# A change to a kernel

A Trainium2 kernel in Tile for eight cores. Each change is traced through the code before it is run; then its result is given, and at the end why.

## The inputs

From the reference program:

~~~python
D_MODEL = 1024
BATCH = 1
SEQ = 256
DEPTH = 4
CTX_LEN = 256
GRID_W = 64
N_MIXERS = 3
EPS = 1e-6
NA_HEADS = 16
NA_HEAD_DIM = D_MODEL // NA_HEADS
NA_KH = 8
NA_KW = 16
NA_SCALE = NA_HEAD_DIM ** -0.5
RET_HEADS = 4
RET_QK_DIM = D_MODEL // RET_HEADS
RET_V_DIM = 2 * D_MODEL // RET_HEADS
RET_CHUNK = 128
ROPE_BASE = 10000.0
CONV_WIDTH = 31
FFN_HIDDEN = 2816
FFN_CONV_WIDTH = 3
N_NA_LAYERS = (DEPTH + 2) // 3
N_RET_LAYERS = (DEPTH + 1) // 3
N_CONV_LAYERS = DEPTH // 3
kernel_name = 'hybrid_na_retnet_conformer_dit'
F32 = jnp.float32
~~~

The reference program's inputs, by name, type and shape, before any split over the cores:

~~~text
x: bfloat16 [1, 256, 1024]
c: bfloat16 [1, 1024]
ctx: bfloat16 [1, 256, 1024]
c_ctx: bfloat16 [1024]
ada_w: bfloat16 [4, 1024, 6144]
ada_b: bfloat16 [4, 6144]
norm_mix: bfloat16 [4, 1024]
norm_ffn: bfloat16 [4, 1024]
na_w_qkv: bfloat16 [2, 1024, 3072]
na_w_o: bfloat16 [2, 1024, 1024]
na_q_gain: bfloat16 [2, 64]
na_k_gain: bfloat16 [2, 64]
na_rpb: bfloat16 [2, 16, 15, 31]
ret_w_q: bfloat16 [1, 1024, 1024]
ret_w_k: bfloat16 [1, 1024, 1024]
ret_w_v: bfloat16 [1, 1024, 2048]
ret_w_g: bfloat16 [1, 1024, 2048]
ret_w_o: bfloat16 [1, 2048, 1024]
ret_gn_gain: bfloat16 [1, 2048]
ret_decay_logit: bfloat16 [1, 2, 4]
cv_w_pw1: bfloat16 [1, 1024, 2048]
cv_b_pw1: bfloat16 [1, 2048]
cv_w_dw: bfloat16 [1, 31, 1024]
cv_b_dw: bfloat16 [1, 1024]
cv_ln_g: bfloat16 [1, 1024]
cv_ln_b: bfloat16 [1, 1024]
cv_w_pw2: bfloat16 [1, 1024, 1024]
cv_b_pw2: bfloat16 [1, 1024]
ffn_w_up: bfloat16 [4, 1024, 5632]
ffn_w_dw: bfloat16 [4, 3, 2816]
ffn_b_dw: bfloat16 [4, 2816]
ffn_w_down: bfloat16 [4, 2816, 1024]
~~~

## The kernel

This version passes the check below. Parts that the changes do not touch are left out, as marked.

~~~python
import numpy as np
import concourse.bass as bass
from concourse import mybir
BF = mybir.dt.bfloat16
FH = mybir.dt.float16
F32 = mybir.dt.float32
ACT = mybir.ActivationFunctionType
OP = mybir.AluOpType
AX = mybir.AxisListType
ALL = ("core_a", "core_b", "hbm")
PAIR = ("core_a", "core_b")
GROUPS = [list(range(8))]
EPS = 1e-6
HID = 352
MT = [(0, 128), (128, 128), (256, 96)]
def input_shard_spec():
    return {
        "x": (None, None, ALL), "c": (None, ALL), "ctx": (None, None, ALL), "c_ctx": (ALL,),
        "ada_w": (None, ALL, None),
        "norm_mix": (None, ALL), "norm_ffn": (None, ALL),
        "na_w_o": (None, None, ALL), "na_rpb": (None, ALL, None, None),
        "ret_w_q": (None, None, PAIR), "ret_w_k": (None, None, PAIR),
# ... lines 23 to 29 left out
    }
def MANUAL(E):
    return {E.PE, E.Pool, E.DVE, E.Activation}
def _tables():
# ... lines 34 to 56 left out
def kernel(tc, ins, outs):
    K(tc, ins, outs).run()
class K:
    def __init__(self, tc, ins, outs):
        self.tc, self.nc, self.ins, self.out = tc, tc.nc, ins, outs[0]
    def run(self):
        tc = self.tc
        with tc.sbuf_pool(name="cst", bufs=1) as self.cp, \
# ... lines 65 to 68 left out
            self.big = {s: [self.cp.tile([128, 8, 256], FH, name=f"big_{s}{b}") for b in range(2)] for s in "cx"}
            self.small = {s: [self.cp.tile([128, 8, 4], F32, name=f"small_{s}{b}") for b in range(2)] for s in "cx"}
            self.nbig = {"c": 0, "x": 0}
            self.nsmall = {"c": 0, "x": 0}
            self.adad = [self.cp.tile([128, 8, 12], F32, name=f"adad{l}") for l in range(4)]
            outsb = [t[:] for d in (self.big, self.small) for s in "cx" for t in d[s]] + [t[:] for t in self.adad]
            with tc.collective(replica_groups=GROUPS, shared_outs=outsb, sems=56) as self.cc:
                self.isem = 0
                self.body()
    def bcast(self, dst, src, **kw):
        sem = self.cc.sems[self.isem]
        self.isem += 1
        inc = self.cc.remote_dma_broadcast_einops(dst, src, remote_sem=sem, **kw)
        self.cc.wait_inc(sem, inc, acquire=[dst])
    def nextbig(self, s):
        t = self.big[s][self.nbig[s] % 2]
        self.nbig[s] += 1
        return t
    def gather(self, s, src):
        d = self.nextbig(s)
        v = d[:] if src.dtype == FH else d[:].bitcast(src.dtype)
        self.bcast(v, src, repeat="R p f -> S p R f")
        return v
    def gather_small(self, s, src, n):
        d = self.small[s][self.nsmall[s] % 2]
        self.nsmall[s] += 1
        self.bcast(d[:, :, 0:n], src, repeat="R p f -> S p R f")
        return d
    def load(self, dst, src):
        i = self.nc.sync.dma_start(out=dst, in_=src)
        if len(self.loads) >= 3:
            self.tc.add_manual_dep(i.ins, self.loads[-3].ins.name,
                                   mybir.DependencyInfo(mybir.DependencyClass.Sync, mybir.DependencyReason.DATA), reason="pace")
        self.loads.append(i)
        return i
    def body(self):
        nc, cp, ap, ins = self.nc, self.cp, self.ap, self.ins
# ... lines 106 to 113 left out
        cin = cp.tile([128, 2], BF, name="cin")
# ... lines 115 to 117 left out
        for s, n in (("c", "ctx"), ("x", "x")):
            xin[s] = cp.tile([128, 2, 128], BF, name=f"xin_{s}")
            nc.scalar.dma_start(out=xin[s][:], in_=ins[n][0, :, :].rearrange("(t p) d -> p t d", p=128))
        identf = cp.tile([128, 128], F32, name="identf")
        nc.scalar.dma_start(out=identf[:], in_=tb1[:, :])
        self.adaw = {}
        self.ada_load(0)
        NV = 69
        vin = cp.tile([NV, 128], BF, name="vin")
# ... lines 127 to 137 left out
        fin = cp.tile([16, HID], BF, name="fin")
        w.dma_start(out=fin[0:12, :], in_=ins["ffn_w_dw"][:, :, :].rearrange("l t c -> (l t) c"))
        w.dma_start(out=fin[12:16, :], in_=ins["ffn_b_dw"][:, :])
        gin = cp.tile([4, 128], BF, name="gin")
# ... lines 142 to 144 left out
        tb = cp.tile([128, 1024], F32, name="tbl")
        w.dma_start(out=tb[:, 0:256], in_=tb2[:, 0:256])
        raws = [self.bias_raw(j) for j in range(2)]
# ... lines 148 to 150 left out
        self.perc = cp.tile([128, 257], F32, name="perc")
        q.dma_start(out=self.perc[:], in_=tb3[:, :, :].rearrange("c p f -> p c f")[:, bass.ds(pid, 1), :])
        dl = cp.tile([128, 2], BF, name="dl")
        w.dma_start(out=dl[:], in_=bass.AP(tensor=self.ins["ret_decay_logit"], offset=0, ap=[[0, 128], [1, 2]]))
        self.identf = identf
        self.ident = cp.tile([128, 128], BF, name="ident")
        nc.vector.tensor_copy(out=self.ident[:], in_=identf[:])
        self.identh = cp.tile([128, 128], FH, name="identh")
        nc.vector.tensor_copy(out=self.identh[:], in_=identf[:])
        self.onecol = cp.tile([128, 1], BF, name="onecol")
        nc.vector.memset(self.onecol[:], 1.0)
        self.onecolf = cp.tile([128, 1], F32, name="onecolf")
        nc.vector.memset(self.onecolf[:], 1.0)
        self.mhalf = cp.tile([128, 4], F32, name="mhalf")
        nc.vector.memset(self.mhalf[:], -0.5)
        self.xs = {}
        for s in "cx":
            self.xs[s] = cp.tile([128, 256], F32, name=f"xs_{s}")
            p = self.pt.tile([128, 256], BF, name="ptp", tag="tp")
# ... lines 170 to 172 left out
        self.sc = cp.tile([128, 2], FH, name="sc")
        nc.scalar.activation(out=self.sc[:], in_=cin[:], func=ACT.Silu)
        self.mod, self.am = {}, {}
        rs0 = {s: self.norm_stats(s) for s in "cx"}
        p = self.pt.tile([128, 256], BF, name="ptp", tag="tp")
        nc.tensor.transpose(p[:, 0:NV], vin[:, :], self.ident[0:NV, 0:NV])
        self.vec = cp.tile([128, NV], F32, name="vec")
        nc.vector.tensor_copy(out=self.vec[:], in_=p[:, 0:NV])
        self.ada_fin(0, self.ada_mm(0))
        h = {t: self.norm_apply(t, 0, 0, rs0[t]) for t in "cx"}
        p = self.pt.tile([128, 256], BF, name="ptp", tag="tp")
        self.dw = cp.tile([128, 3, 16], F32, name="dw")
# ... lines 185 to 187 left out
        p = self.pt.tile([128, 256], BF, name="ptp", tag="tp")
        nc.tensor.transpose(p[:, 0:4], gin[:, :], self.ident[0:4, 0:4])
        g4 = cp.tile([128, 4], F32, name="g4")
        nc.vector.tensor_copy(out=g4[:], in_=p[:, 0:4])
        self.qkg = cp.tile([128, 2], F32, name="qkg")
        nc.vector.scalar_tensor_tensor(out=self.qkg[:], in0=g4[:, 0:2], scalar=0.125, in1=g4[:, 2:4], op0=OP.mult, op1=OP.mult)
        self.rev = cp.tile([128, 128], BF, name="rev")
# ... lines 195 to 198 left out
        for s in "cx":
            for m in range(3):
                t = cp.tile([128, 258], F32, name=f"upad_{s}{m}")
# ... lines 202 to 205 left out
        for s in "cx":
            t = self.cp.tile([128, 286], BF, name=f"cpad_{s}")
# ... lines 208 to 210 left out
        self.load_ffn(0)
        self.ada_load(1)
        self.load_ret()
        self.load_ffn(1)
        self.ada_load(2)
        self.load_conv()
        self.load_ffn(2)
        self.ada_load(3)
        self.load_na(1)
        self.load_ffn(3)
        self.flags = set()
        E = mybir.EngineType
        with self.tc.manual_schedule(engines=MANUAL(E)):
            self.merge({"c": self.stream("c", h["c"]), "x": self.stream("x", h["x"]), "f": self.filler(raws, dl)})
        p = self.pm.tile([128, 512], F32, name="pmm", tag="mm")
        for t in range(2):
            nc.tensor.transpose(p[:, t * 128:t * 128 + 128], self.xs["x"][:, t * 128:t * 128 + 128], identf[:])
        ob = ap.tile([128, 256], BF, name="ob")
        nc.vector.tensor_copy(out=ob[:], in_=p[:, 0:256])
        fin_ = self.gather("x", ob[:])
        for t in range(2):
            eng = nc.sync if t == 0 else nc.scalar
            eng.dma_start(out=self.out[0, t * 128:t * 128 + 128, :].rearrange("p (r c) -> p r c", r=8),
                          in_=fin_[:, :, t * 128:t * 128 + 128])
    def merge(self, gens):
        now = 0.0
        ready = {g: 0.0 for g in gens}
        ready["f"] = 0.0
        blocked = {}
        pend = dict(gens)
        while pend:
            cand = []
            for g in pend:
                need = blocked.get(g)
                if need and not need <= self.flags:
                    continue
                cand.append((max(ready[g], now) + (0.6 if g == "f" else 0.0), "cxf".index(g), g))
            if not cand:
                raise RuntimeError(f"stuck {blocked} {sorted(self.flags)}")
            g = min(cand)[2]
            now = max(now, ready[g])
            try:
                pe, wait, *need = next(pend[g])
            except StopIteration:
                del pend[g]
                continue
            blocked[g] = set(need)
            now += pe
            ready[g] = now + wait
    def stream(self, s, h):
        for l in range(4):
            if l in (0, 3):
                yield from self.na_s(s, l // 3, h)
                if l == 3 and s == "c":
                    return
            elif l == 1:
                yield from self.ret_s(s, h)
            else:
                yield from self.conv_s(s, h)
            h = yield from self.norm_s(s, l, 1)
            yield from self.ffn_s(s, l, h)
            if l < 3:
                h = yield from self.norm_s(s, l + 1, 0)
    def filler(self, raws, dl):
        for l in range(1, 4):
            yield 0.0, 0.0, f"ffn{l - 1}c"
            src = self.ada_mm(l)
            yield 2.5, 0.5
            self.ada_fin(l, src)
            self.flags.add(f"mod{l}")
            yield 0.0, 0.0
            if l == 1:
                self.build_bias(1, raws[1])
                yield 0.0, 1.0
                self.ret_masks(dl)
                self.flags.add("masks")
                yield 0.0, 1.0
                self.build_diag()
                self.flags.add("diag")
                yield 0.0, 1.0
    def ada_load(self, l):
        w = self.wp.tile([128, 6144], BF, name="adaw", tag="adaw", bufs=1)
        for i in range(4):
            self.load(w[:, i * 1536:i * 1536 + 1536], self.ins["ada_w"][l, :, i * 1536:i * 1536 + 1536])
        self.adaw[l] = w
    def ada(self, l):
        self.ada_fin(l, self.ada_mm(l))
    def ada_mm(self, l):
        nc, cp = self.nc, self.cp
        w = self.adaw[l]
        p = self.pm.tile([128, 512], F32, name="pmm", tag="mm")
        for t in range(48):
            nc.tensor.matmul(p[:, t * 2:t * 2 + 2], lhsT=w[:, t * 128:t * 128 + 128], rhs=self.sc[:], start=True, stop=True)
        src = self.ap.tile([128, 8, 6, 2], F32, name="adas", bufs=1)
        nc.vector.tensor_copy(out=src[:].rearrange("p s j v -> p j s v"),
                              in_=p[:, 0:96].rearrange("p (j s v) -> p j s v", j=6, s=8))
        return src
    def ada_fin(self, l, src):
        nc, cp = self.nc, self.cp
        d = self.adad[l]
        self.bcast(d[:], src[:].rearrange("p s j v -> p s (j v)"), rearrange="R p S f -> S p R f")
        mod = cp.tile([128, 6, 2], F32, name=f"mod{l}")
        nc.vector.tensor_reduce(out=mod[:].rearrange("p j v -> p (j v)"), in_=d[:].rearrange("p r f -> p f r"), axis=AX.X, op=OP.add)
        nc.vector.tensor_tensor(out=mod[:], in0=mod[:],
                                in1=self.vec[:, l * 6:l * 6 + 6].unsqueeze(2).to_broadcast([128, 6, 2]), op=OP.add)
        am = cp.tile([128, 2, 2], F32, name=f"am{l}")
        for i, (sc, nv) in enumerate(((1, 24 + l), (4, 28 + l))):
            nc.vector.tensor_scalar(out=am[:, i, :], in0=mod[:, sc, :], scalar1=1.0, scalar2=self.vec[:, nv:nv + 1],
                                    op0=OP.add, op1=OP.mult)
        self.mod[l], self.am[l] = mod, am
    @staticmethod
    def v(s):
        return 0 if s == "x" else 1
    def norm(self, s, l, which):
        return self.norm_apply(s, l, which, self.norm_stats(s))
    def norms(self, st, l, which):
        rs = {s: self.norm_stats(s) for s in st}
        return {s: self.norm_apply(s, l, which, rs[s]) for s in st}
    def norm_s(self, s, l, which):
        yield 0.0, 0.9
        g = self.norm_parts(s)
        next(g)
        yield 0.05, 2.6, *([f"mod{l}"] if l and not which else [])
        pb = next(g)
        h = self.norm_apply(s, l, which, pb)
        yield 0.5, 3.6
        return h
    def norm_stats(self, s):
        g = self.norm_parts(s)
        next(g)
        return next(g)
    def norm_parts(self, s):
        nc, ap = self.nc, self.ap
        xs = self.xs[s]
        sq = ap.tile([128, 256], BF, name="sq", tag=f"sq{s}", bufs=1)
        nc.scalar.activation(out=sq[:], in_=xs[:], func=ACT.Square)
        p = self.pt.tile([128, 256], F32, name="ptp", tag="tp")
        for t in range(2):
            nc.tensor.matmul(p[:, t:t + 1], lhsT=sq[:, t * 128:t * 128 + 128], rhs=self.onecol[:], start=True, stop=True)
        ss = ap.tile([128, 2], F32, name="ss", tag=f"ss{s}")
        nc.vector.tensor_copy(out=ss[:], in_=p[:, 0:2])
        d = self.gather_small(s, ss[:], 2)
        yield None
        tot = ap.tile([128, 2], F32, name="tot", tag=f"tot{s}")
        nc.vector.tensor_reduce(out=tot[:], in_=d[:, :, 0:2].rearrange("p r f -> p f r"), axis=AX.X, op=OP.add)
        nc.vector.tensor_scalar(out=tot[:], in0=tot[:], scalar1=1.0 / 1024, scalar2=EPS, op0=OP.mult, op1=OP.add)
        rs = ap.tile([128, 2], F32, name="rs", tag=f"rs{s}")
        nc.gpsimd.tensor_tensor(out=rs[:], in0=tot[:], in1=self.mhalf[:, 0:2], op=OP.pow)
        pb = self.pt.tile([128, 256], F32, name="ptp", tag="tp")
        for t in range(2):
            nc.tensor.matmul(pb[:, t * 128:t * 128 + 128], lhsT=rs[:, t:t + 1].to_broadcast([128, 128]), rhs=self.identf[:],
                             start=True, stop=True)
        yield pb
    def norm_apply(self, s, l, which, pb):
        nc, ap = self.nc, self.ap
        xs, v = self.xs[s], self.v(s)
        tmp = ap.tile([128, 256], F32, name="ntmp", tag=f"ntmp{s}", bufs=1)
        nc.vector.scalar_tensor_tensor(out=tmp[:], in0=pb[:], scalar=self.am[l][:, which, v:v + 1], in1=xs[:],
                                       op0=OP.mult, op1=OP.mult)
        hs = ap.tile([128, 256], FH, name="hs", tag=f"hs{s}")
        nc.vector.tensor_scalar(out=hs[:], in0=tmp[:], scalar1=self.mod[l][:, 3 * which, v:v + 1], scalar2=None, op0=OP.add)
        return self.gather(s, hs[:])
    def residual(self, s, l, j, p):
        v = self.v(s)
        xs = self.xs[s]
        self.nc.vector.scalar_tensor_tensor(out=xs[:], in0=p, scalar=self.mod[l][:, j, v:v + 1], in1=xs[:],
                                            op0=OP.mult, op1=OP.add)
    def load_ffn(self, l):
        ins, pid = self.ins, self.pid
        wu = self.wp.tile([128, 8, 2 * HID], BF, name="wup", tag="wup", bufs=2)
        for hf in range(2):
            for j in range(2):
                self.load(wu[:, hf * 4:hf * 4 + 4, j * HID:j * HID + HID],
                          ins["ffn_w_up"][l, hf * 512:hf * 512 + 512, :].rearrange("(k p) c -> p k c", p=128)[:, :, bass.ds(pid * HID + j * 2816, HID)])
        wd = self.wp.tile([128, 3, 1024], BF, name="wdn", tag="wdn", bufs=2)
        self.load(wd[:, 0:2, :], ins["ffn_w_down"][l, 0:256, :].rearrange("(k p) c -> p k c", p=128))
        self.load(wd[0:96, 2, :], ins["ffn_w_down"][l, 256:352, :])
        if not hasattr(self, "wffn"):
            self.wffn = {}
        self.wffn[l] = (wu, wd)
    def ffn_s(self, s, l, h):
        nc, ap = self.nc, self.ap
        wu, wd = self.wffn[l]
        prod = ap.tile([128, 3, 256], BF, name="prod", tag=f"prod{s}", bufs=1)
        for m, (o, w) in enumerate(MT):
            p = self.pm.tile([128, 512], F32, name="pmm", tag="mm")
# ... lines 397 to 402 left out
            t = ap.tile([128, 256], F32, name="ct", tag="ct", bufs=3)
# ... lines 404 to 409 left out
            g = ap.tile([128, 256], F32, name="cg", tag="cg", bufs=3)
# ... lines 411 to 414 left out
        y = ap.tile([128, 8, 256], BF, name="ysb", tag=f"ysb{s}", bufs=1)
        for c2 in range(4):
            p = self.pm.tile([128, 512], F32, name="pmm", tag="mm")
# ... lines 418 to 425 left out
        d = self.nextbig(s)[:].bitcast(BF)
        self.bcast(d, y[:], rearrange="R p S f -> S p R f")
        yield 0.65, 3.2
        p = self.pm.tile([128, 512], F32, name="pmm", tag="mm")
# ... lines 430 to 433 left out
    def evac(self, out, in_, i):
        if i % 2 == 0:
            self.nc.vector.tensor_copy(out=out, in_=in_)
        else:
            self.nc.scalar.activation(out=out, in_=in_, func=ACT.Copy)
    def load_na(self, j):
        ins, pid = self.ins, self.pid
        wq = self.wp.tile([128, 8, 384], BF, name="wqkv", tag="wqkv", bufs=1)
        for i in range(3):
            self.load(wq[:, :, i * 128:i * 128 + 128],
                      ins["na_w_qkv"][j, :, :].rearrange("(k p) c -> p k c", p=128)[:, :, bass.ds(pid * 128 + i * 1024, 128)])
        wo = self.wp.tile([128, 8, 128], BF, name="wo", tag="wo", bufs=1)
        self.load(wo[:], ins["na_w_o"][j, :, :].rearrange("(k p) c -> p k c", p=128))
        self.wna = getattr(self, 'wna', {})
        self.wna[j] = (wq, wo)
    def bias_raw(self, j):
        nc = self.nc
        raw = self.ap.tile([128, 2, 6, 64], BF, name="braw", tag="hq", bufs=2)
        r = self.ins["na_rpb"]
        for h in range(2):
            for par in range(2):
                off = (j * 2 + h) * 465 + (7 - par - 2) * 31 - 48
                self.nc.sync.dma_start(out=raw[par * 64:par * 64 + 64, h, :, :],
                                       in_=bass.AP(tensor=r, offset=off, ap=[[1, 64], [31, 6], [1, 64]]))
        return raw
    def build_bias(self, j, raw):
        nc = self.nc
        b = self.cp.tile([128, 2, 6, 64], BF, name=f"bias{j}")
        m01 = self.tbl[:, 128:192].unsqueeze(1).to_broadcast([128, 12, 64])
        mneg = self.tbl[:, 192:256].unsqueeze(1).to_broadcast([128, 12, 64])
        rv = raw[:].rearrange("p h a b -> p (h a) b")
        nc.vector.tensor_tensor(out=rv, in0=rv, in1=m01, op=OP.mult)
        nc.vector.tensor_tensor(out=b[:].rearrange("p h a b -> p (h a) b"), in0=rv, in1=mneg, op=OP.add)
        self.bias[j] = b
    def na_s(self, s, j, h):
# ... lines 469 to 472 left out
        if s == "c":
            self.nak, self.nav = {}, {}
        qT = ap.tile([128, 256], FH, name="qT", tag=f"qT{s}", bufs=1)
        kT = ap.tile([128, 256], FH, name="kT", tag=f"kT{s}", bufs=1)
        vv = ap.tile([128, 2, 128], BF, name="vv", tag=f"vv{s}", bufs=1)
        self.nak[s], self.nav[s] = kT, vv
        sq = ap.tile([128, 2, 256], F32, name="qsq", tag="qsq", bufs=1)
        ms = ap.tile([128, 2, 4], F32, name="qms", tag=f"qms{s}", bufs=1)
        rs = ap.tile([128, 2, 4], F32, name="qrs", tag=f"qrs{s}", bufs=1)
        ps = []
        for t in range(2):
            p = self.pm.tile([128, 512], F32, name="pmm", tag="mm")
            ps.append(p)
            for k in range(8):
                nc.tensor.matmul(p[:, 0:384], lhsT=h[:, k, t * 128:t * 128 + 128], rhs=wq[:, k, :], start=(k == 0), stop=(k == 7))
            nc.scalar.activation(out=sq[:, t, :], in_=p[:, 0:256], func=ACT.Square, scale=0.125)
            nc.vector.tensor_reduce(out=ms[:, t, :], in_=sq[:, t, :].rearrange("p (g d) -> p g d", g=4), axis=AX.X, op=OP.add)
            nc.vector.tensor_scalar(out=ms[:, t, :], in0=ms[:, t, :], scalar1=EPS, scalar2=None, op0=OP.add)
            nc.gpsimd.tensor_tensor(out=rs[:, t, :], in0=ms[:, t, :], in1=self.mhalf[:], op=OP.pow)
            nc.scalar.activation(out=vv[:, t, :], in_=p[:, 256:384], func=ACT.Copy)
            yield 1.3, (1.0 if t else 0.0)
        for t in range(2):
            p = ps[t]
            qk = ap.tile([128, 256], FH, name="qkn", tag="rqT", bufs=2)
# ... lines 497 to 500 left out
            pp = self.pt.tile([128, 256], FH, name="ptp", tag="tp")
# ... lines 502 to 505 left out
            if t == 1:
                self.flags.add(f"nakv{j}{s}")
            yield 0.12, (0.6 if t else 0.3), *([f"nakv{j}c"] if t else [])
        if l == 3 and s == "c":
            return
        keys = ["x", "c"] if s == "x" else ["c"]
        nk = 256 * len(keys)
        PT = [ap.tile([128, 4, 256], FH, name="PT", tag=f"PT{hd}", bufs=1) for hd in range(2)]
        Ps = {}
        for hd in range(2):
            b0 = hd * 64
            for t in range(2):
                p = self.pm.tile([128, 512], F32, name="pmm", tag="mm")
                for ki, ks in enumerate(keys):
                    has_bias = ks == "x"
                    nc.tensor.matmul(p[:, ki * 256:ki * 256 + 256], lhsT=qT[b0:b0 + 64, t * 128:t * 128 + 128],
                                     rhs=self.nak[ks][b0:b0 + 64, :], start=True, stop=not has_bias)
                    if has_bias:
                        nc.tensor.matmul(p[:, ki * 256:ki * 256 + 256], lhsT=self.rev[:], rhs=bias[:, hd, 2 - 2 * t:6 - 2 * t, :].rearrange("p a b -> p (a b)"), start=False, stop=True)
                mx = ap.tile([128, 1], F32, name="mx", tag="mx", bufs=4)
                nc.vector.tensor_reduce(out=mx[:], in_=p[:, 0:nk], axis=AX.X, op=OP.max, negate=True)
                sm = ap.tile([128, 1], F32, name="sm", tag="sm", bufs=4)
                P = ap.tile([128, nk], FH, name="P", tag=f"P{s}", bufs=4)
                nc.scalar.activation(out=P[:, 0:nk], in_=p[:, 0:nk], func=ACT.Exp, bias=mx[:], scale=1.0, accum_out=sm[:])
                Ps[hd, t] = (P, sm)
                yield 0.35 if nk == 512 else 0.12, 0.0
        for hd in range(2):
            for t in range(2):
# ... lines 534 to 537 left out
                pp = self.pt.tile([128, 512], FH, name="ptp", tag="tp")
                for kt in range(nk // 128):
                    nc.tensor.transpose(pp[:, kt * 128:kt * 128 + 128], P[:, kt * 128:kt * 128 + 128], self.identh[:])
                self.evac(PT[hd][:, 0:nk // 128, t * 128:t * 128 + 128], pp[:, 0:nk].rearrange("p (a b) -> p a b", b=128), hd + t)
                yield 0.25 if nk == 512 else 0.12, 0.0
        yield 0.0, 0.7
        po = self.pm.tile([128, 512], F32, name="pmm", tag="mm")
        for hd in range(2):
            b0 = hd * 64
            for kt in range(nk // 128):
                nc.tensor.matmul(po[b0:b0 + 64, 0:256], lhsT=self.nav[keys[kt // 2]][:, kt % 2, b0:b0 + 64], rhs=PT[hd][:, kt, :],
                                 start=(kt == 0), stop=(kt == nk // 128 - 1))
        oT = ap.tile([128, 256], BF, name="oT", tag=f"oT{s}", bufs=1)
        nc.scalar.activation(out=oT[:], in_=po[:, 0:256], func=ACT.Copy)
        od = self.gather(s, oT[:])
        yield 0.9 if nk == 512 else 0.45, 3.2
        p = self.pm.tile([128, 512], F32, name="pmm", tag="mm")
# ... lines 555 to 558 left out
    def load_ret(self):
        ins = self.ins
        self.wret = {}
        for n, c in (("k", 256), ("q", 256), ("v", 512), ("g", 512)):
            w = self.wp.tile([128, 8, c], BF, name=f"wr{n}")
            for hf in range(c // 256):
                kk = 8 // (c // 256)
                self.load(w[:, hf * kk:hf * kk + kk, :], ins[f"ret_w_{n}"][0, hf * kk * 128:(hf + 1) * kk * 128, :].rearrange("(k p) c -> p k c", p=128))
            self.wret[n] = w
        w = self.wp.tile([128, 4, 1024], BF, name="wro")
        for hf in range(2):
            self.load(w[:, hf * 2:hf * 2 + 2, :], ins["ret_w_o"][0, hf * 256:hf * 256 + 256, :].rearrange("(k p) c -> p k c", p=128))
        self.wret["o"] = w
        self.gn = self.cp.tile([128, 512], BF, name="gn")
        self.load(self.gn[:], bass.AP(tensor=ins["ret_gn_gain"], offset=0, ap=[[0, 128], [1, 512]]))
    def ret_masks(self, dl):
        nc, cp, ap = self.nc, self.cp, self.ap
        g = nc.vector
        ng = cp.tile([128, 2], F32, name="lg_n")
        ab = cp.tile([128, 2], F32, name="lg_a")
        lg = cp.tile([128, 2], F32, name="lg")
        g.tensor_scalar(out=ng[:], in0=dl[:], scalar1=-1.0, scalar2=None, op0=OP.mult)
        nc.vector.tensor_tensor(out=ab[:], in0=ng[:], in1=dl[:], op=OP.min)
        nc.scalar.activation(out=ab[:], in_=ab[:], func=ACT.Exp)
        nc.scalar.activation(out=ab[:], in_=ab[:], func=ACT.Ln, bias=self.onecolf[:])
        g.tensor_scalar(out=ng[:], in0=dl[:], scalar1=0.0, scalar2=None, op0=OP.min)
        g.tensor_tensor(out=lg[:], in0=ng[:], in1=ab[:], op=OP.subtract)
        d = ap.tile([128, 256], F32, name="rd", tag="ct", bufs=3)
        e = ap.tile([128, 256], F32, name="re", tag="ct", bufs=3)
        t1 = ap.tile([128, 256], F32, name="rt1", tag="cg", bufs=3)
        m = ap.tile([128, 256], F32, name="rm", tag="cg", bufs=3)
        M = cp.tile([128, 4, 128], F32, name="retM")
        Mc = M[:, 0:2, :].rearrange("p a b -> p (a b)")
        Ms = M[:, 2:4, :].rearrange("p a b -> p (a b)")
        off = self.perc[:, 256:257]
        g.tensor_scalar(out=d[:], in0=self.tbl[:, 256:512], scalar1=off, scalar2=None, op0=OP.add)
        g.tensor_scalar(out=e[:], in0=d[:], scalar1=0.0, scalar2=None, op0=OP.max)
        nc.scalar.activation(out=Ms, in_=e[:], func=ACT.Exp, scale=lg[:, 0:1])
        g.tensor_scalar(out=m[:], in0=d[:], scalar1=0.0, scalar2=0.0625, op0=OP.is_ge, op1=OP.mult)
        g.tensor_tensor(out=Ms, in0=Ms, in1=m[:], op=OP.mult)
        g.tensor_scalar(out=e[:], in0=d[:], scalar1=-1.0, scalar2=0.0, op0=OP.mult, op1=OP.max)
        nc.scalar.activation(out=t1[:], in_=e[:], func=ACT.Exp, scale=lg[:, 1:2])
        g.tensor_scalar(out=m[:], in0=d[:], scalar1=0.0, scalar2=0.0625, op0=OP.is_le, op1=OP.mult)
        g.tensor_tensor(out=t1[:], in0=t1[:], in1=m[:], op=OP.mult)
        g.tensor_tensor(out=Ms, in0=Ms, in1=t1[:], op=OP.add)
        g.tensor_scalar(out=e[:], in0=d[:], scalar1=256.0, scalar2=None, op0=OP.add)
        nc.scalar.activation(out=Mc, in_=e[:], func=ACT.Exp, scale=lg[:, 0:1])
        g.tensor_scalar(out=e[:], in0=d[:], scalar1=-1.0, scalar2=256.0, op0=OP.mult, op1=OP.add)
        nc.scalar.activation(out=t1[:], in_=e[:], func=ACT.Exp, scale=lg[:, 1:2])
        g.tensor_tensor(out=Mc, in0=Mc, in1=t1[:], op=OP.add)
        g.tensor_scalar(out=Mc, in0=Mc, scalar1=0.0625, scalar2=None, op0=OP.mult)
        self.retM = M
    def rope(self, out, p, cos, sin, n):
        nc, ap = self.nc, self.ap
        a = ap.tile([128, 2, 256], F32, name="ropa", tag="PT0", bufs=1)
        b = ap.tile([128, 2, 256], F32, name="ropb", tag="PT1", bufs=1)
        pv = p[:, 0:2 * n].rearrange("p (h n) -> p h n", h=2)
        nc.vector.tensor_tensor(out=a[:, :, 0:n], in0=pv, in1=cos.unsqueeze(1).to_broadcast([128, 2, n]), op=OP.mult)
        nc.vector.tensor_tensor(out=b[:, :, 0:n], in0=pv, in1=sin.unsqueeze(1).to_broadcast([128, 2, n]), op=OP.mult)
        nc.vector.tensor_tensor(out=out[:, 0, :], in0=a[:, 0, 0:n], in1=b[:, 1, 0:n], op=OP.subtract)
        nc.vector.tensor_tensor(out=out[:, 1, :], in0=b[:, 0, 0:n], in1=a[:, 1, 0:n], op=OP.add)
    def ret_s(self, s, h):
        nc, ap = self.nc, self.ap
        w = self.wret
        if s == "c":
            self.rk, self.rv_ = {}, {}
            self.half = nc.vector.partition_id() & 1
        half = self.half
        kT, V, y = self.rk, self.rv_, {}
        hq = ap.tile([128, 8, 128], FH, name="hq", tag="hq", bufs=2)
        nc.vector.tensor_copy(out=hq[:], in_=h[:, :, bass.ds(half * 128, 128)])
        p = self.pm.tile([128, 512], F32, name="pmm", tag="mm")
        for dt in range(2):
# ... lines 632 to 635 left out
        kT[s] = ap.tile([128, 2, 256], BF, name="rkT", tag=f"rkT{s}", bufs=1)
# ... lines 637 to 640 left out
        p = self.pm.tile([128, 512], F32, name="pmm", tag="mm")
# ... lines 642 to 646 left out
        qT = ap.tile([128, 2, 128], BF, name="rqT", tag="rqT", bufs=2)
# ... lines 648 to 651 left out
        V[s] = ap.tile([128, 2, 512], BF, name="rV", tag=f"rV{s}", bufs=1)
        for t in range(2):
            p = self.pm.tile([128, 512], F32, name="pmm", tag="mm")
# ... lines 655 to 658 left out
        p = self.pm.tile([128, 512], F32, name="pmm", tag="mm")
        for k in range(8):
            nc.tensor.matmul(p[:], lhsT=hq[:, k, :], rhs=w["g"][:, k, :], start=(k == 0), stop=(k == 7))
        sg = ap.tile([128, 512], BF, name="rsg", tag="rsg", bufs=2)
# ... lines 663 to 667 left out
        keys = ["c", "x"] if s == "x" else ["c"]
        nt = 2 * len(keys)
        p = self.pm.tile([128, 512], F32, name="pmm", tag="mm")
        for kt in range(nt):
# ... lines 672 to 674 left out
        PT = ap.tile([128, 4, 128], BF, name="rPT", tag="rPT", bufs=2)
        m0 = 4 - nt
        M = self.retM[:, m0:4, :]
        nc.vector.tensor_tensor(out=PT[:, 0:nt, :], in0=p[:, 0:nt * 128].rearrange("p (a b) -> p a b", b=128), in1=M, op=OP.mult)
        yield nt * 0.12, 0.8
        p = self.pm.tile([128, 512], F32, name="pmm", tag="mm")
        for kt in range(nt):
            nc.tensor.matmul(p[:], lhsT=PT[:, kt, :], rhs=V[keys[kt // 2]][:, kt % 2, :], start=(kt == 0), stop=(kt == nt - 1))
        st = ap.tile([128, 6], F32, name="rst", tag="rst", bufs=2)
        nc.vector.bn_stats(out=st[:], in_=p[:])
        mv = ap.tile([128, 2], F32, name="rmv", tag="rmv", bufs=2)
        nc.vector.bn_aggr(out=mv[:], in_=st[:])
        ve = ap.tile([128, 1], F32, name="rve", tag="rve", bufs=2)
        nc.vector.tensor_scalar(out=ve[:], in0=mv[:, 1:2], scalar1=EPS, scalar2=None, op0=OP.add)
        rs = ap.tile([128, 1], F32, name="rrs", tag="rrs", bufs=2)
        nc.gpsimd.tensor_tensor(out=rs[:], in0=ve[:], in1=self.mhalf[:, 0:1], op=OP.pow)
        on = ap.tile([128, 512], BF, name="ron", tag="ron", bufs=2)
# ... lines 692 to 694 left out
        pp = self.pt.tile([128, 512], BF, name="ptp", tag="tp")
        for vt in range(4):
            nc.tensor.transpose(pp[:, vt * 128:vt * 128 + 128], on[:, vt * 128:vt * 128 + 128], self.ident[:])
        zT = ap.tile([128, 4, 128], BF, name="rzT", tag="rzT", bufs=2)
        nc.scalar.activation(out=zT[:].rearrange("p a b -> p (a b)"), in_=pp[:], func=ACT.Copy)
        yield 0.22, 0.8
        y[s] = ap.tile([128, 8, 128], BF, name="ryb", tag=f"ysb{s}", bufs=1)
        for c4 in range(2):
            p = self.pm.tile([128, 512], F32, name="pmm", tag="mm")
# ... lines 704 to 711 left out
        d = self.nextbig(s)[:].bitcast(BF)
        self.bcast(d[:, 0:4, :].rearrange("p a (b f) -> p (a b) f", b=2), y[s][:], rearrange="R p S f -> S p R f")
        yield 1.06, 2.6
        p = self.pm.tile([128, 512], F32, name="pmm", tag="mm")
# ... lines 716 to 719 left out
    def load_conv(self):
        nc, ins, pid = self.nc, self.ins, self.pid
        w1 = self.wp.tile([128, 8, 256], BF, name="wpw1")
        for i in range(2):
            self.load(w1[:, :, i * 128:i * 128 + 128],
                      ins["cv_w_pw1"][0, :, :].rearrange("(k p) c -> p k c", p=128)[:, :, bass.ds(pid * 128 + i * 1024, 128)])
        w2 = self.wp.tile([128, 8, 128], BF, name="wpw2")
        self.load(w2[:], ins["cv_w_pw2"][0, :, :].rearrange("(k p) c -> p k c", p=128))
        diag = self.wp.tile([128, 31, 128], BF, name="diag")
        self.wcv = (w1, w2, diag)
    def build_diag(self):
        diag = self.wcv[2]
        for t in range(31):
            self.nc.vector.tensor_scalar(out=diag[:, t, :], in0=self.ident[:], scalar1=self.vec[:, 36 + t:37 + t], scalar2=None, op0=OP.mult)
    def conv_s(self, s, h):
        nc, ap = self.nc, self.ap
        w1, w2, diag = self.wcv
        vec = self.vec
        p = self.pm.tile([128, 512], F32, name="pmm", tag="mm")
        for i in (1, 0):
            for k in range(8):
                nc.tensor.matmul(p[:, i * 256:i * 256 + 256], lhsT=w1[:, k, i * 128:i * 128 + 128], rhs=h[:, k, :],
                                 start=(k == 0), stop=(k == 7))
            if i:
                yield 0.9, 0.0
        sg = ap.tile([128, 256], F32, name="csg", tag="rsg", bufs=2)
        nc.scalar.activation(out=sg[:], in_=p[:, 256:512], func=ACT.Sigmoid, bias=vec[:, 68:69])
        nc.vector.scalar_tensor_tensor(out=self.cpad[s][:, 15:271], in0=p[:, 0:256], scalar=vec[:, 67:68], in1=sg[:],
                                       op0=OP.add, op1=OP.mult)
        yield 0.9, 0.7, "diag"
        p = self.pm.tile([128, 512], F32, name="pmm", tag="mm")
        for t in range(31):
            nc.tensor.matmul(p[:, 0:256], lhsT=diag[:, t, :], rhs=self.cpad[s][:, t:t + 256], start=(t == 0), stop=(t == 30))
            if t in (7, 15, 23):
                yield 0.87, 0.0
        uc = ap.tile([128, 256], F32, name="cuc", tag="rPT", bufs=2)
        nc.vector.tensor_scalar(out=uc[:], in0=p[:, 0:256], scalar1=vec[:, 32:33], scalar2=None, op0=OP.add)
        sq = ap.tile([128, 256], F32, name="csq", tag="ron", bufs=2)
        nc.scalar.activation(out=sq[:], in_=p[:, 0:256], func=ACT.Square, bias=vec[:, 32:33])
        yield 0.87, 0.7
        pst = self.pt.tile([128, 256], F32, name="ptp", tag="tp")
        for t in range(2):
            nc.tensor.matmul(pst[:, t:t + 1], lhsT=uc[:, t * 128:t * 128 + 128], rhs=self.onecolf[:], start=True, stop=True)
            nc.tensor.matmul(pst[:, 2 + t:3 + t], lhsT=sq[:, t * 128:t * 128 + 128], rhs=self.onecolf[:], start=True, stop=True)
        ss = ap.tile([128, 4], F32, name="css", tag="css", bufs=2)
        nc.vector.tensor_copy(out=ss[:], in_=pst[:, 0:4])
        d = self.gather_small(s, ss[:], 4)
        tot = ap.tile([128, 4], F32, name="ctot", tag="ctot", bufs=2)
        nc.vector.tensor_reduce(out=tot[:], in_=d[:].rearrange("p r f -> p f r"), axis=AX.X, op=OP.add)
        nc.vector.tensor_scalar(out=tot[:], in0=tot[:], scalar1=1.0 / 1024, scalar2=None, op0=OP.mult)
        m2 = ap.tile([128, 2], F32, name="cm2", tag="cm2", bufs=2)
        nc.vector.tensor_tensor(out=m2[:], in0=tot[:, 0:2], in1=tot[:, 0:2], op=OP.mult)
        nc.vector.scalar_tensor_tensor(out=m2[:], in0=tot[:, 2:4], scalar=EPS, in1=m2[:], op0=OP.add, op1=OP.subtract)
        rs = ap.tile([128, 2], F32, name="crs", tag="crs", bufs=2)
        nc.gpsimd.tensor_tensor(out=rs[:], in0=m2[:], in1=self.mhalf[:, 0:2], op=OP.pow)
        yield 0.1, 3.0
        pb = self.pm.tile([128, 512], F32, name="pmm", tag="mm")
        for t in range(2):
            nc.tensor.matmul(pb[:, t * 128:t * 128 + 128], lhsT=tot[:, t:t + 1].to_broadcast([128, 128]), rhs=self.identf[:], start=True, stop=True)
        for t in range(2):
            nc.tensor.matmul(pb[:, 256 + t * 128:256 + t * 128 + 128], lhsT=rs[:, t:t + 1].to_broadcast([128, 128]), rhs=self.identf[:], start=True, stop=True)
        nc.vector.tensor_tensor(out=uc[:], in0=uc[:], in1=pb[:, 0:256], op=OP.subtract)
        nc.vector.tensor_tensor(out=uc[:], in0=uc[:], in1=pb[:, 256:512], op=OP.mult)
        sl = ap.tile([128, 256], BF, name="csl", tag=f"csl{s}", bufs=1)
        nc.scalar.activation(out=sl[:], in_=uc[:], func=ACT.Silu, scale=vec[:, 33:34], bias=vec[:, 34:35])
        d = self.gather(s, sl[:])
        yield 0.85, 4.2
        p = self.pm.tile([128, 512], F32, name="pmm", tag="mm")
        for k in range(8):
            nc.tensor.matmul(p[:, 0:256], lhsT=w2[:, k, :], rhs=d[:, k, :], start=(k == 0), stop=(k == 7))
        yb = ap.tile([128, 256], F32, name="cyb", tag="rzT", bufs=2)
        nc.vector.tensor_scalar(out=yb[:], in0=p[:, 0:256], scalar1=vec[:, 35:36], scalar2=None, op0=OP.add)
        self.residual(s, 2, 2, yb[:])
        yield 0.9, 0.4
~~~

## The check

Each version is built for the chip and then run in the instruction-level simulator with its race detector on. The run must end, and the outputs must be finite and agree with the reference within bounds. A version can fail by a data race, a semaphore race, a deadlock, NaN or inf, wrong values, a read of memory that it has not written, or a refusal by the build. The simulator fills memory that was never written with NaN and refuses most reads of bytes that still belong to an earlier tile. Tile gives a tile its slot at its first write; tiles of one tag take their slots in the order in which the code first writes them, while other ready work may be reordered; a deadlock over slots is found when the kernel is built.

## Change 1, to the kernel above

~~~diff
--- before.py
+++ after.py
@@ -74,7 +74,8 @@
             outsb = [t[:] for d in (self.big, self.small) for s in "cx" for t in d[s]] + [t[:] for t in self.adad]
             with tc.collective(replica_groups=GROUPS, shared_outs=outsb, sems=56) as self.cc:
                 self.isem = 0
-                self.body()
+                with tc.manual_schedule(engines=MANUAL(mybir.EngineType)):
+                    self.body()
     def bcast(self, dst, src, **kw):
         sem = self.cc.sems[self.isem]
         self.isem += 1
@@ -173,12 +174,17 @@
         self.sc = cp.tile([128, 2], FH, name="sc")
         nc.scalar.activation(out=self.sc[:], in_=cin[:], func=ACT.Silu)
         self.mod, self.am = {}, {}
-        rs0 = {s: self.norm_stats(s) for s in "cx"}
+        np_ = {s: self.norm_parts(s) for s in "cx"}
+        for s in "cx":
+            next(np_[s])
+        src = self.ada_mm(0)
+        self.ada_send(0, src)
+        rs0 = {s: next(np_[s]) for s in "cx"}
         p = self.pt.tile([128, 256], BF, name="ptp", tag="tp")
         nc.tensor.transpose(p[:, 0:NV], vin[:, :], self.ident[0:NV, 0:NV])
         self.vec = cp.tile([128, NV], F32, name="vec")
         nc.vector.tensor_copy(out=self.vec[:], in_=p[:, 0:NV])
-        self.ada_fin(0, self.ada_mm(0))
+        self.ada_fin(0)
         h = {t: self.norm_apply(t, 0, 0, rs0[t]) for t in "cx"}
         p = self.pt.tile([128, 256], BF, name="ptp", tag="tp")
         self.dw = cp.tile([128, 3, 16], F32, name="dw")
@@ -213,15 +219,15 @@
         self.load_ret()
         self.load_ffn(1)
         self.ada_load(2)
+        self.load_na(1)
         self.load_conv()
+        self.ada_load(3)
         self.load_ffn(2)
-        self.ada_load(3)
-        self.load_na(1)
         self.load_ffn(3)
         self.flags = set()
-        E = mybir.EngineType
-        with self.tc.manual_schedule(engines=MANUAL(E)):
-            self.merge({"c": self.stream("c", h["c"]), "x": self.stream("x", h["x"]), "f": self.filler(raws, dl)})
+        self.nak, self.nav, self.rk, self.rv_ = {}, {}, {}, {}
+        self.half = nc.vector.partition_id() & 1
+        self.merge({"c": self.stream("c", h["c"]), "x": self.stream("x", h["x"]), "f": self.filler(raws, dl)})
         p = self.pm.tile([128, 512], F32, name="pmm", tag="mm")
         for t in range(2):
             nc.tensor.transpose(p[:, t * 128:t * 128 + 128], self.xs["x"][:, t * 128:t * 128 + 128], identf[:])
@@ -233,9 +239,8 @@
             eng.dma_start(out=self.out[0, t * 128:t * 128 + 128, :].rearrange("p (r c) -> p r c", r=8),
                           in_=fin_[:, :, t * 128:t * 128 + 128])
     def merge(self, gens):
-        now = 0.0
-        ready = {g: 0.0 for g in gens}
-        ready["f"] = 0.0
+        now = dma = 0.0
+        ready = {"c": 0.0, "x": 1.4, "f": 3.0}
         blocked = {}
         pend = dict(gens)
         while pend:
@@ -244,7 +249,7 @@
                 need = blocked.get(g)
                 if need and not need <= self.flags:
                     continue
-                cand.append((max(ready[g], now) + (0.6 if g == "f" else 0.0), "cxf".index(g), g))
+                cand.append((max(ready[g], now) + (0.6 if g == "f" else 0.0), "xcf".index(g), g))
             if not cand:
                 raise RuntimeError(f"stuck {blocked} {sorted(self.flags)}")
             g = min(cand)[2]
@@ -255,8 +260,12 @@
                 del pend[g]
                 continue
             blocked[g] = set(need)
-            now += pe
-            ready[g] = now + wait
+            now += pe * 1.22
+            if isinstance(wait, tuple):
+                dma = max(dma, now + wait[0]) + wait[1]
+                ready[g] = dma + wait[2]
+            else:
+                ready[g] = now + wait
     def stream(self, s, h):
         for l in range(4):
             if l in (0, 3):
@@ -272,22 +281,26 @@
             if l < 3:
                 h = yield from self.norm_s(s, l + 1, 0)
     def filler(self, raws, dl):
+        yield 0.0, 0.0, "attn0x"
         for l in range(1, 4):
-            yield 0.0, 0.0, f"ffn{l - 1}c"
             src = self.ada_mm(l)
-            yield 2.5, 0.5
-            self.ada_fin(l, src)
+            self.ada_send(l, src)
+            yield 2.0, 4.0
+            self.ada_fin(l)
             self.flags.add(f"mod{l}")
-            yield 0.0, 0.0
             if l == 1:
+                yield 0.0, 1.0
                 self.build_bias(1, raws[1])
                 yield 0.0, 1.0
                 self.ret_masks(dl)
                 self.flags.add("masks")
-                yield 0.0, 1.0
-                self.build_diag()
+                yield 0.0, 0.0, "ffn0x"
+            elif l == 2:
+                for t in range(0, 31, 4):
+                    yield 0.0, 2.0
+                    self.build_diag(t, min(t + 4, 31))
                 self.flags.add("diag")
-                yield 0.0, 1.0
+                yield 0.0, 0.0, "ffn1x"
     def ada_load(self, l):
         w = self.wp.tile([128, 6144], BF, name="adaw", tag="adaw", bufs=1)
         for i in range(4):
@@ -305,10 +318,11 @@
         nc.vector.tensor_copy(out=src[:].rearrange("p s j v -> p j s v"),
                               in_=p[:, 0:96].rearrange("p (j s v) -> p j s v", j=6, s=8))
         return src
-    def ada_fin(self, l, src):
+    def ada_send(self, l, src):
+        self.bcast(self.adad[l][:], src[:].rearrange("p s j v -> p s (j v)"), rearrange="R p S f -> S p R f")
+    def ada_fin(self, l):
         nc, cp = self.nc, self.cp
         d = self.adad[l]
-        self.bcast(d[:], src[:].rearrange("p s j v -> p s (j v)"), rearrange="R p S f -> S p R f")
         mod = cp.tile([128, 6, 2], F32, name=f"mod{l}")
         nc.vector.tensor_reduce(out=mod[:].rearrange("p j v -> p (j v)"), in_=d[:].rearrange("p r f -> p f r"), axis=AX.X, op=OP.add)
         nc.vector.tensor_tensor(out=mod[:], in0=mod[:],
@@ -327,13 +341,13 @@
         rs = {s: self.norm_stats(s) for s in st}
         return {s: self.norm_apply(s, l, which, rs[s]) for s in st}
     def norm_s(self, s, l, which):
-        yield 0.0, 0.9
+        yield 0.0, 1.25
         g = self.norm_parts(s)
         next(g)
-        yield 0.05, 2.6, *([f"mod{l}"] if l and not which else [])
+        yield 0.05, (0.85, 0.05, 1.6), *([f"mod{l}"] if l and not which else [])
         pb = next(g)
         h = self.norm_apply(s, l, which, pb)
-        yield 0.5, 3.6
+        yield 0.7, (1.6, 1.46, 0.35)
         return h
     def norm_stats(self, s):
         g = self.norm_parts(s)
@@ -425,7 +439,7 @@
                 yield 0.65, 0.0
         d = self.nextbig(s)[:].bitcast(BF)
         self.bcast(d, y[:], rearrange="R p S f -> S p R f")
-        yield 0.65, 3.2
+        yield 0.65, (1.3, 1.46, 0.35)
         p = self.pm.tile([128, 512], F32, name="pmm", tag="mm")
         for r in range(8):
             nc.tensor.matmul(p[:, 0:256], lhsT=self.ident[:], rhs=d[:, r, :], start=(r == 0), stop=(r == 7))
@@ -470,13 +484,10 @@
         l = 3 * j
         wq, wo = self.wna[j]
         bias = self.bias[j]
-        if s == "c":
-            self.nak, self.nav = {}, {}
         qT = ap.tile([128, 256], FH, name="qT", tag=f"qT{s}", bufs=1)
         kT = ap.tile([128, 256], FH, name="kT", tag=f"kT{s}", bufs=1)
         vv = ap.tile([128, 2, 128], BF, name="vv", tag=f"vv{s}", bufs=1)
-        self.nak[s], self.nav[s] = kT, vv
-        sq = ap.tile([128, 2, 256], F32, name="qsq", tag="qsq", bufs=1)
+        self.nak[j, s], self.nav[j, s] = kT, vv
         ms = ap.tile([128, 2, 4], F32, name="qms", tag=f"qms{s}", bufs=1)
         rs = ap.tile([128, 2, 4], F32, name="qrs", tag=f"qrs{s}", bufs=1)
         ps = []
@@ -485,8 +496,9 @@
             ps.append(p)
             for k in range(8):
                 nc.tensor.matmul(p[:, 0:384], lhsT=h[:, k, t * 128:t * 128 + 128], rhs=wq[:, k, :], start=(k == 0), stop=(k == 7))
-            nc.scalar.activation(out=sq[:, t, :], in_=p[:, 0:256], func=ACT.Square, scale=0.125)
-            nc.vector.tensor_reduce(out=ms[:, t, :], in_=sq[:, t, :].rearrange("p (g d) -> p g d", g=4), axis=AX.X, op=OP.add)
+            sq = ap.tile([128, 256], F32, name="qsq", tag="qsq", bufs=2)
+            nc.scalar.activation(out=sq[:], in_=p[:, 0:256], func=ACT.Square, scale=0.125)
+            nc.vector.tensor_reduce(out=ms[:, t, :], in_=sq[:].rearrange("p (g d) -> p g d", g=4), axis=AX.X, op=OP.add)
             nc.vector.tensor_scalar(out=ms[:, t, :], in0=ms[:, t, :], scalar1=EPS, scalar2=None, op0=OP.add)
             nc.gpsimd.tensor_tensor(out=rs[:, t, :], in0=ms[:, t, :], in1=self.mhalf[:], op=OP.pow)
             nc.scalar.activation(out=vv[:, t, :], in_=p[:, 256:384], func=ACT.Copy)
@@ -510,7 +522,7 @@
             return
         keys = ["x", "c"] if s == "x" else ["c"]
         nk = 256 * len(keys)
-        PT = [ap.tile([128, 4, 256], FH, name="PT", tag=f"PT{hd}", bufs=1) for hd in range(2)]
+        PT = [ap.tile([128, nk // 128, 256], FH, name="PT", tag=f"PT{hd}" if s == "x" else f"PTc{hd}", bufs=1) for hd in range(2)]
         Ps = {}
         for hd in range(2):
             b0 = hd * 64
@@ -519,12 +531,12 @@
                 for ki, ks in enumerate(keys):
                     has_bias = ks == "x"
                     nc.tensor.matmul(p[:, ki * 256:ki * 256 + 256], lhsT=qT[b0:b0 + 64, t * 128:t * 128 + 128],
-                                     rhs=self.nak[ks][b0:b0 + 64, :], start=True, stop=not has_bias)
+                                     rhs=self.nak[j, ks][b0:b0 + 64, :], start=True, stop=not has_bias)
                     if has_bias:
                         nc.tensor.matmul(p[:, ki * 256:ki * 256 + 256], lhsT=self.rev[:], rhs=bias[:, hd, 2 - 2 * t:6 - 2 * t, :].rearrange("p a b -> p (a b)"), start=False, stop=True)
                 mx = ap.tile([128, 1], F32, name="mx", tag="mx", bufs=4)
                 nc.vector.tensor_reduce(out=mx[:], in_=p[:, 0:nk], axis=AX.X, op=OP.max, negate=True)
-                sm = ap.tile([128, 1], F32, name="sm", tag="sm", bufs=4)
+                sm = ap.tile([128, 1], F32, name="sm", tag=f"sm{s}", bufs=4)
                 P = ap.tile([128, nk], FH, name="P", tag=f"P{s}", bufs=4)
                 nc.scalar.activation(out=P[:, 0:nk], in_=p[:, 0:nk], func=ACT.Exp, bias=mx[:], scale=1.0, accum_out=sm[:])
                 Ps[hd, t] = (P, sm)
@@ -545,12 +557,13 @@
         for hd in range(2):
             b0 = hd * 64
             for kt in range(nk // 128):
-                nc.tensor.matmul(po[b0:b0 + 64, 0:256], lhsT=self.nav[keys[kt // 2]][:, kt % 2, b0:b0 + 64], rhs=PT[hd][:, kt, :],
+                nc.tensor.matmul(po[b0:b0 + 64, 0:256], lhsT=self.nav[j, keys[kt // 2]][:, kt % 2, b0:b0 + 64], rhs=PT[hd][:, kt, :],
                                  start=(kt == 0), stop=(kt == nk // 128 - 1))
+        self.flags.add(f"attn{j}{s}")
         oT = ap.tile([128, 256], BF, name="oT", tag=f"oT{s}", bufs=1)
         nc.scalar.activation(out=oT[:], in_=po[:, 0:256], func=ACT.Copy)
         od = self.gather(s, oT[:])
-        yield 0.9 if nk == 512 else 0.45, 3.2
+        yield 0.9 if nk == 512 else 0.45, (1.2, 1.46, 0.35)
         p = self.pm.tile([128, 512], F32, name="pmm", tag="mm")
         for k in range(8):
             nc.tensor.matmul(p[:, 0:256], lhsT=wo[:, k, :], rhs=od[:, k, :], start=(k == 0), stop=(k == 7))
@@ -620,9 +633,6 @@
     def ret_s(self, s, h):
         nc, ap = self.nc, self.ap
         w = self.wret
-        if s == "c":
-            self.rk, self.rv_ = {}, {}
-            self.half = nc.vector.partition_id() & 1
         half = self.half
         kT, V, y = self.rk, self.rv_, {}
         hq = ap.tile([128, 8, 128], FH, name="hq", tag="hq", bufs=2)
@@ -711,7 +721,7 @@
                 yield 1.06, 0.0
         d = self.nextbig(s)[:].bitcast(BF)
         self.bcast(d[:, 0:4, :].rearrange("p a (b f) -> p (a b) f", b=2), y[s][:], rearrange="R p S f -> S p R f")
-        yield 1.06, 2.6
+        yield 1.06, (1.3, 0.73, 0.35)
         p = self.pm.tile([128, 512], F32, name="pmm", tag="mm")
         for r in range(4):
             nc.tensor.matmul(p[:, 0:256], lhsT=self.ident[:], rhs=d[:, r, :], start=(r == 0), stop=(r == 3))
@@ -727,9 +737,9 @@
         self.load(w2[:], ins["cv_w_pw2"][0, :, :].rearrange("(k p) c -> p k c", p=128))
         diag = self.wp.tile([128, 31, 128], BF, name="diag")
         self.wcv = (w1, w2, diag)
-    def build_diag(self):
+    def build_diag(self, lo, hi):
         diag = self.wcv[2]
-        for t in range(31):
+        for t in range(lo, hi):
             self.nc.vector.tensor_scalar(out=diag[:, t, :], in0=self.ident[:], scalar1=self.vec[:, 36 + t:37 + t], scalar2=None, op0=OP.mult)
     def conv_s(self, s, h):
         nc, ap = self.nc, self.ap
@@ -772,7 +782,7 @@
         nc.vector.scalar_tensor_tensor(out=m2[:], in0=tot[:, 2:4], scalar=EPS, in1=m2[:], op0=OP.add, op1=OP.subtract)
         rs = ap.tile([128, 2], F32, name="crs", tag="crs", bufs=2)
         nc.gpsimd.tensor_tensor(out=rs[:], in0=m2[:], in1=self.mhalf[:, 0:2], op=OP.pow)
-        yield 0.1, 3.0
+        yield 0.1, (0.85, 0.05, 2.0)
         pb = self.pm.tile([128, 512], F32, name="pmm", tag="mm")
         for t in range(2):
             nc.tensor.matmul(pb[:, t * 128:t * 128 + 128], lhsT=tot[:, t:t + 1].to_broadcast([128, 128]), rhs=self.identf[:], start=True, stop=True)
@@ -783,7 +793,7 @@
         sl = ap.tile([128, 256], BF, name="csl", tag=f"csl{s}", bufs=1)
         nc.scalar.activation(out=sl[:], in_=uc[:], func=ACT.Silu, scale=vec[:, 33:34], bias=vec[:, 34:35])
         d = self.gather(s, sl[:])
-        yield 0.85, 4.2
+        yield 0.85, (2.2, 1.46, 0.35)
         p = self.pm.tile([128, 512], F32, name="pmm", tag="mm")
         for k in range(8):
             nc.tensor.matmul(p[:, 0:256], lhsT=w2[:, k, :], rhs=d[:, k, :], start=(k == 0), stop=(k == 7))
~~~

### Trace

1. The hunks in order.
   - `run`: `self.body()` is wrapped in `manual_schedule` for PE, Pool, DVE and Activation.
   - Prelude: the c and x norm sends, then `ada_mm(0)`, `ada_send`, the two `pb` tiles (tag `tp`), `vec`, `ada_fin(0)`.
   - Loads: `load_na(1)` moves ahead of `load_conv`, and `ada_load(3)` ahead of `load_ffn(2)`.
   - `nak`, `nav`, `rk`, `rv_` and `half` are created before `merge`, and the inner manual block goes.
   - `merge`: x wins ties, and waits may be tuples.
   - `filler`: gated on `attn0x`, `ffn0x`, `ffn1x`; diag is built in eight pieces.
   - `ada_fin` is split into send and finish.
   - `na_s`: dict keys are `(j, s)`; `qsq` is [128,256] with two slots; c gets tags `PTc0/1`; `sm` is per stream.
   - `ret_s` loses its initialisation. The remaining yields change only numbers.

2. Prelude reads. `ada_mm(0)` reads `self.sc`, written two lines earlier, and `adaw[0]`, loaded by `self.ada_load(0)`. `ada_send` broadcasts `adas` into `adad[0]`, and `bcast` ends in `wait_inc(sem, inc, acquire=[dst])` on the same bytes. `ada_fin(0)` reads `adad[0]` and `self.vec`, both written earlier. Each `norm_parts` generator is advanced exactly twice.

3. Does program order close a cycle over `tp` in the prelude? The c and x `p` tiles close with `tensor_copy(out=ss...)`. Then `pb` c, `pb` x and the `vec` tile are live together, because `norm_apply` needs `vec` through `ada_fin`. That is three live tiles. The old code had the same order: both `norm_stats`, then the `vec` transpose, then `ada_fin`, then `norm_apply`. First writes within a tag follow code order there too, so two slots would already have been a cycle. At least three slots exist, and three suffice.

4. Semaphores. `ada` takes 4, norms send 15 small and 15 large (c has 7 norms, x has 8), attention outputs 3, FFN 7, retention 2, conv 4, final 1. The total is 51, below `sems=56`. Each index is used once, and every core traces the same order, so no wait can be met by another broadcast.

5. Remote buffers. Per stream, `nbig` alternates 0, 1, 0, 1: h, od, h, y and so on. Round n+2 overwrites round n's buffer. A core reaches it after receiving round n+1 from all cores, and each core's round n+1 depends on results made from round n. Small buffers have a large exchange between uses. The per-stream order is unchanged.

6. Load order. Loads carry the pace edge to `self.loads[-3]`.
   - `ada_load(2)` needs `ada_mm(1)`, traced after `attn0x`, which uses only layer 0 weights.
   - `load_na(1)` needs both layer 0 attentions finished. Work traced before that is at most FFN 0 and retention, whose loads come earlier.
   - `load_conv` takes fresh tiles.
   - `ada_load(3)` needs `ada_mm(2)`, whose weight was loaded before. Conv cannot precede it, because `norm_s` waits for `mod2`.
   - `load_ffn(2)` needs FFN 0 ended, `load_ffn(3)` needs FFN 1 ended.

   No consumer waits for a load queued behind its own release.

7. Can `merge` get stuck? `attn0x` is added in x's layer 0, which needs only `nakv0c`. Then come `mod1` and `masks`. FFN flags lie in omitted lines; the old filler used `ffn{l-1}c`, and whether x's is named alike is not visible. `ffn0x` leads to `mod2`, then to diag without another flag. `ffn1x` leads to `mod3`. x reaches FFN 1 without needing `mod2`. No circular flag is printed.

8. `hq` tag, two slots: `raws[0]` and `raws[1]` occupy them first. Can x's `hq` be traced before `build_bias(1, raws[1])`, leaving DVE to wait on its own later instruction? `mod1` is flagged at T, and the filler returns at T+1.0, ranked at T+1.6. A stream released at T runs `norm_apply`: 0.7 × 1.22 = 0.85, plus 1.6 + 1.46 + 0.35, so about T+4.3 at the earliest for its `hq`. Only the other stream could starve the filler. With x as the starver: from `attn0x` at A, `mod1` falls near A+6.5, while x reaches FFN 0 only near A+11, after waits of about 3, 1.25, 2.5 and 3.4. With c in FFN 0, c's own `hq` comes after FFN 0's own exchange and two more. `build_bias(1)` therefore precedes both, by this estimate.

9. `PT0/PT1` with one slot each: x's attention and `rope` share them. Can `rope` land between x's first `evac` and `po`? `rope` needs `mod1`, which needs `attn0x`, set after the last `po` matmul. At layer 3, c needs `mod3`, hence `ffn1x`, so x's retention is past. c's layer 0 now has its own tags. It evacuates `nk // 128` = 2 blocks, matching the new shape.

10. Other shared tags. `rqT`, `rsg`, `rPT`, `ron`, `rzT` have two slots, at most one held per stream. `sm` is four per stream for four `(hd, t)` pairs, which removes sharing between streams. `qsq` is written and reduced in one step. `mm` in layer 0: c t0, x t0, x t1, c t1 gives four open tiles. The old tie order reached c, c, x, x, also four. The filler's tile comes after `attn0x`, so x's pair is closed.

11. `ct` and `cg`, three slots: `ret_masks` holds two of each in one step. If both streams held a `ct` tile across a yield in FFN 0, that makes four and a cycle. The old filler started after `ffn0c`; now c may be inside FFN 0. The yields between those lines are omitted, so this stays open.

12. Keys. `nak[j, "c"]` is stored before c sets `nakv{j}c`, and x waits on that flag before scoring. `rk["c"]` for x depends on omitted yields; c starts 1.4 earlier and has less attention work. `kTc` of layer 3 is allocated after `ffn1x`, long after x read layer 0's.

13. Diag pieces: `range(0, 31, 4)` gives 0–4, then 12–16, last 28–31, covering 31 taps. `conv_s` waits for `diag` before its first tap matmul. `vec` and `ident` are already written.

14. Space and operands. `PTc` adds 2 × 1024 bytes per partition, `sm` four small tiles, `qsq` nothing. Growth is small. No new operand type appears; Pool still touches SBUF only, as the Trainium skill requires in its PSUM page.

15. Weighing: no printed line fails on every schedule. Deadlock over `ct`/`cg` or `hq` ranks first among the possible faults, then a missing key in retention at build. The riskiest new access is the DVE write of `hq` after `raws[1]`; `build_bias(1, raws[1])`, traced one filler step after `mod1`, closes it by timing. The forecast is a pass, with deadlock as the main alternative.

Verdict before the run: it passes the check (chance of passing: 73 in 100).

### Result

The version passed the check.

## Why change 1 passed

A near version deadlocked:

~~~text
concourse.bass_interp.DeadlockException: Deadlock detected!
Tile adaw_393 (needed by I-394, InstDMACopy from kernel.py::99) is waiting for a slot of tag 'adaw' (without tag= or offset=, a tile's tag is its name) of pool 'wts' (bufs=1); all of that tag's slots are held by adaw_365.
Tile qsq_456 (needed by I-468, InstActivation from kernel.py::500) is waiting for a slot of tag 'qsq' (without tag= or offset=, a tile's tag is its name) of pool 'act' (bufs=1); all of that tag's slots are held by qsq_436.
If the tiles on a line above must be live at the same time, raise bufs= for their tag or give some of them another tag.
[cut]
~~~

From that version to this one (the hunks that bear on the fault; 3 others are left out):

~~~diff
--- before.py
+++ after.py
@@ -489,5 +489,4 @@
         vv = ap.tile([128, 2, 128], BF, name="vv", tag=f"vv{s}", bufs=1)
         self.nak[j, s], self.nav[j, s] = kT, vv
-        sq = ap.tile([128, 2, 256], F32, name="qsq", tag="qsq", bufs=1)
         ms = ap.tile([128, 2, 4], F32, name="qms", tag=f"qms{s}", bufs=1)
         rs = ap.tile([128, 2, 4], F32, name="qrs", tag=f"qrs{s}", bufs=1)
@@ -498,6 +497,7 @@
             for k in range(8):
                 nc.tensor.matmul(p[:, 0:384], lhsT=h[:, k, t * 128:t * 128 + 128], rhs=wq[:, k, :], start=(k == 0), stop=(k == 7))
-            nc.scalar.activation(out=sq[:, t, :], in_=p[:, 0:256], func=ACT.Square, scale=0.125)
-            nc.vector.tensor_reduce(out=ms[:, t, :], in_=sq[:, t, :].rearrange("p (g d) -> p g d", g=4), axis=AX.X, op=OP.add)
+            sq = ap.tile([128, 256], F32, name="qsq", tag="qsq", bufs=2)
+            nc.scalar.activation(out=sq[:], in_=p[:, 0:256], func=ACT.Square, scale=0.125)
+            nc.vector.tensor_reduce(out=ms[:, t, :], in_=sq[:].rearrange("p (g d) -> p g d", g=4), axis=AX.X, op=OP.add)
             nc.vector.tensor_scalar(out=ms[:, t, :], in0=ms[:, t, :], scalar1=EPS, scalar2=None, op0=OP.add)
             nc.gpsimd.tensor_tensor(out=rs[:, t, :], in0=ms[:, t, :], in1=self.mhalf[:], op=OP.pow)
~~~

It could most easily have broken in layer 0 attention, where `merge` now interleaves the streams. c's first QKV step moves `now` to 1.3 × 1.22 = 1.586. c is then ready at 1.586 and x (ready 1.4) also competes at 1.586, and "xcf" gives the tie to x. The order is c t0, x t0, x t1, c t1.

The near version made one `qsq` [128, 2, 256] per stream, under one shared tag with bufs=1, and held it over `yield 1.3`. x's first Square then waits for c's tile, whose second half comes later on the same manually ordered Activation queue. The message names this: `qsq_456`, needed by an InstActivation, waits for `qsq_436`. Which stream owns which is likely c for 436. The `adaw` line is likely a consequence: `ada_mm(1)` is gated behind `attn0x`.

The passing version writes `sq` and reduces it inside one step, before the yield. No later queue entry is needed to free a slot; bufs=2 only adds overlap.

The kernel before the change kept the single tile safely: after c t0 both streams competed at 1.3, and "cxf" gave that tie to c, so c t0 and c t1 came before x t0. The rule comes from the code and message: a tile's release must not sit behind its waiter on an ordered queue.

On a chip. No chip run of this version is shown, and a pass in the simulator leaves that open.

The trace in hindsight. Step 10 decided it: "`qsq` is written and reduced in one step" is the right reason, given in one sentence without tracing the old hold; the last step ranked `hq` as riskiest instead. False in step 10: "The old tie order reached c, c, x, x, also four." At `now` 3.9 the old tie went to c's first normalisation step, before x t1, so three `mm` tiles stayed open, not four. The change raised this peak; the pool's slot count is left out, and the pass settles that it suffices. Two slips changed nothing: in step 2 `self.sc` is written five lines before `ada_mm(0)`, not "two lines earlier", and the list in step 13 goes from 0–4 to 12–16 without the pieces 4–8 and 8–12. Steps 8 and 12 rested on time estimates, and 7, 11 and 12 on left-out lines; the pass settles for this trace order the doubts over `hq`, `ct`/`cg`, the FFN flags and the retention keys.

To carry over. When a change alters how two generator streams interleave under manual scheduling, check each shared-tag tile held across a yield: replay the merge ties and see whether its release lies behind the other stream's first write on the same engine.
